# A change to a kernel

A Trainium2 kernel in raw Bass. Each change is traced through the code before it is run; then its result is given, and at the end why.

## The inputs

From the reference program:

~~~python
D_MODEL = 1024
BATCH = 1
SEQ = 256
DEPTH = 2
DEC_BATCH = 8
DEC_SEQ = 1
PAST_LEN = 1024
PAGE_SIZE = 128
BRANCH_W = D_MODEL // 2
HEAD_DIM = 64
ROPE_THETA = 500000.0
EPS = 1e-6
NEG = -1e30
FORCE = 1e9
Q_BLOCK = 128
HG_HEADS = 4
HG_K = BRANCH_W // HG_HEADS
HG_V = BRANCH_W // HG_HEADS
HG_CHUNK = 64
DSA_HEADS = BRANCH_W // HEAD_DIM
DSA_KV_HEADS = 2
IDX_HEADS = 8
IDX_DIM = 64
DSA_TOPK = 256
NSA_HEADS = BRANCH_W // HEAD_DIM
NSA_KV_HEADS = 2
CMP_BLOCK = 32
CMP_STRIDE = 16
CMP_HIDDEN = HEAD_DIM
SEL_BLOCK = 64
SEL_TOPN = 16
WINDOW = 512
DSA_KV_W = DSA_KV_HEADS * HEAD_DIM
NSA_KV_W = NSA_KV_HEADS * HEAD_DIM
IN_SPLITS = (
    HG_HEADS * HG_K, HG_HEADS * HG_K, HG_HEADS * HG_V, BRANCH_W,
    DSA_HEADS * HEAD_DIM, DSA_KV_W, DSA_KV_W, IDX_HEADS * IDX_DIM, IDX_DIM, IDX_HEADS, BRANCH_W,
    NSA_HEADS * HEAD_DIM, NSA_KV_W, NSA_KV_W, NSA_KV_W, NSA_KV_W, NSA_KV_W, NSA_KV_W, NSA_HEADS * 3, BRANCH_W,
    D_MODEL, D_MODEL, D_MODEL,
)
def setup_inputs(seed: int = 0) -> dict:
    key = jax.random.key(seed)
    ks = jax.random.split(key, 20)
    nrm = lambda k, shape, scale: scale * jax.random.normal(k, shape, jnp.float32)
    n_pages = PAST_LEN // PAGE_SIZE
    n_used = DEC_BATCH * n_pages
    n_phys = n_used + (n_used + 3) // 4
    page_table = jax.random.permutation(ks[2], n_phys)[:n_used].reshape(DEC_BATCH, n_pages).astype(jnp.int32)
    wc = min(WINDOW, PAST_LEN)
    return {
        'x_prompt': nrm(ks[0], (BATCH, SEQ, D_MODEL), 1.0),
        'x_sample': nrm(ks[1], (DEC_BATCH, DEC_SEQ, D_MODEL), 1.0),
        'cache_kv': nrm(ks[3], (DEPTH, n_phys, PAGE_SIZE, CACHE_W), 1.0),
        'page_table': page_table,
        'state_win': nrm(ks[4], (DEPTH, DEC_BATCH, wc, WIN_W), 1.0),
        'state_hgrn': nrm(ks[5], (DEPTH, DEC_BATCH, HG_HEADS, HG_K, HG_V), 0.3),
        'norm_g': 1.0 + nrm(ks[6], (DEPTH, D_MODEL), 0.02),
        'w_in': nrm(ks[7], (DEPTH, D_MODEL, IN_COLS), D_MODEL ** -0.5),
        'hgrn_lb_logits': nrm(ks[8], (DEPTH, HG_HEADS * HG_K), 0.5),
        'hgrn_onorm_g': 1.0 + nrm(ks[9], (DEPTH, HG_HEADS * HG_V), 0.02),
        'dsa_qk_norm_g': 1.0 + nrm(ks[10], (DEPTH, 2, HEAD_DIM), 0.02),
        'dsa_idx_k_norm_g': 1.0 + nrm(ks[11], (DEPTH, IDX_DIM), 0.02),
        'nsa_qk_norm_g': 1.0 + nrm(ks[12], (DEPTH, 4, HEAD_DIM), 0.02),
        'nsa_cmp_pe': nrm(ks[13], (DEPTH, 2, CMP_BLOCK, HEAD_DIM), 0.1),
        'nsa_cmp_w1': nrm(ks[14], (DEPTH, 2, CMP_BLOCK * HEAD_DIM, CMP_HIDDEN), (CMP_BLOCK * HEAD_DIM) ** -0.5),
        'nsa_cmp_b1': nrm(ks[15], (DEPTH, 2, CMP_HIDDEN), 0.01),
        'nsa_cmp_w2': nrm(ks[16], (DEPTH, 2, CMP_HIDDEN, HEAD_DIM), CMP_HIDDEN ** -0.5),
        'w_branch': nrm(ks[17], (DEPTH, 3, BRANCH_W, D_MODEL), BRANCH_W ** -0.5),
        'w_out': nrm(ks[18], (DEPTH, D_MODEL, D_MODEL), D_MODEL ** -0.5),
    }
def setup_inputs(seed=0):
    import zlib
    import numpy as np
    out = dict(_drawn_inputs(seed))
    spreads = {}
    factors = {'hgrn_onorm_g': 5.776,
     'dsa_qk_norm_g': 7.088,
     'dsa_idx_k_norm_g': 6.094,
     'nsa_qk_norm_g': 4.405,
     'nsa_cmp_pe': 5.228,
     'nsa_cmp_b1': 43.758}
    for name, (base, spread) in spreads.items():
        noise = np.random.default_rng([zlib.crc32(name.encode()), seed]).standard_normal(out[name].shape)
        drawn = base * np.exp(spread * noise) if base else spread * noise
        out[name] = jnp.asarray(drawn.astype(out[name].dtype))
    for name, factor in factors.items():
        out[name] = (out[name] * factor).astype(out[name].dtype)
    return out
~~~

## The kernel

This version passes the check below. Parts that the changes do not touch are left out, as marked.

~~~python
import numpy as np
import concourse.bass as bass
from concourse import mybir
from contextlib import ExitStack
F32 = mybir.dt.float32
I32 = mybir.dt.int32
ALU = mybir.AluOpType
ACT = mybir.ActivationFunctionType
AXX = mybir.AxisListType.X
D = 1024
LP = 256
NS = 8
LT = LP + NS
DEPTH = 2
# ... lines 15 to 18 left out
HD = 64
NH = 8
KD = D // 128
TOPK_P, TOPK_S = 64, 256
CB, CS = 32, 16
# ... lines 24 to 42 left out
NZ = 28
# ... lines 44 to 46 left out
SLABS = [
# ... lines 48 to 69 left out
FRONT = ["iq0", "iq1", "ikw", "dkv", "n1", "n2", "n3", "dq0", "ss k", "dq1", "nq0", "ss dq", "nq1"]
# ... lines 71 to 79 left out
SLAB_OF = {s[0]: s for s in SLABS}
# ... lines 81 to 100 left out
JOB_AT, LAST_JOB, NJOB = {}, {}, 0
# ... lines 102 to 173 left out
def hybrid_step(nc, x_prompt, x_sample, cache_kv, page_table, state_win, state_hgrn, norm_g, w_in,
# ... lines 175 to 178 left out
    with ctx:
        def sb(name, shape, dt=F32):
            return ctx.enter_context(nc.sbuf_tensor(name, shape, dt))
        def sem(name):
            return ctx.enter_context(nc.semaphore(name))
        ctx.enter_context(nc.allow_non_contiguous_dma(reason="gains and biases of a few hundred elements"))
        cst = sb("cst", [128, NCONST])
        xT = sb("xT", [128, KD, LT])
        hT = sb("hT", [128, KD, LT])
        slab = sb("slab", [128, NSLOT, 2048])
        w1 = sb("w1", [128, 2, ST, 128])
        w2 = sb("w2", [HD, 3, 128])
# ... lines 191 to 204 left out
        gx = sb("gx", [128, KD])
        gains = sb("gains", [128, 7])
        small_row = sb("small_row", [128, 128])
        gains_row, norm_row = small_row[64:71, 0:HD], small_row[32:32 + KD, :]
        pe_row = small_row[0:CB, :].rearrange("p (a d) -> p a d", a=2)
        gho = sb("gho", [128, 4])
        peT = sb("peT", [128, 2, CB])
        b1 = sb("b1", [128, 2])
# ... lines 213 to 219 left out
        epsb = sb("epsb", [128, 1])
# ... lines 221 to 223 left out
        def at(off, *shape, rows=128):
            n = int(np.prod(shape))
            assert off + n <= ARENA, (off, shape)
            v = arena[0:rows, off:off + n]
            if len(shape) == 2:
                v = v.rearrange("p (a b) -> p a b", a=shape[0])
            if len(shape) == 3:
                v = v.rearrange("p (a b c) -> p a b c", a=shape[0], b=shape[1])
            if len(shape) == 4:
                v = v.rearrange("p (a b c d) -> p a b c d", a=shape[0], b=shape[1], c=shape[2])
            return v
        Z = at(0, NZ, LT)
# ... lines 236 to 256 left out
        S = at(14112, NS, 4, 128)
# ... lines 258 to 306 left out
        idle = at(30400, LT)
# ... lines 308 to 313 stand in the diff
            return cst[0:rows, o:o + w]
        ident, head_ones, ones = K("ident"), K("head_ones"), K("ones")
        lvl = K("levels").rearrange("p (l t) -> p l t", l=8).bitcast(I32)
        causal = K("causal")
        ps = ctx.enter_context(nc.psum_tensor("ps", [128, 8, 512], F32))
        all_steps = []
        class Steps:
            def __init__(self, name, steps, lead=0):
                self.sem, self.steps, self.done, self.lead = sem(name), list(steps), 0, lead
                self.n = len(self.steps)
                all_steps.append(self)
            def __call__(self, r, step):
                return r * self.n + (self.steps.index(step) + 1 + self.lead * self.n)
            def before(self, r, step):
                assert self.lead
                return r * self.n + (self.steps.index(step) + 1)
            def mark(self, step):
                assert self.steps[self.done % len(self.steps)] == step, (step, self.steps, self.done)
# ... lines 332 to 338 stand in the diff
        page_in = [[sem(f"page_in{i}{e}") for e in range(2)] for i in range(4)]
        win_in, rows_out, hg_out, hs_out, y_out, win_out = ([sem(f"win_in{i}") for i in range(2)], sem("rows_out"), sem("hg_out"), sem("hs_out"), sem("y_out"),
                                                    sem("win_out"))
        init_done, windows = sem("init_done"), sem("windows")
# ... lines 343 to 354 stand in the diff
        y_v = Steps("y_v", ["y 0", "y 1", "ys"])
        grp_a = Steps("grp_a", ["sq k", "rs k", "sq dq", "rs dq", "sq nq", "rs nq"])
# ... lines 357 to 409 left out
        seq_cols = slice(LP, LT)
# ... lines 411 to 461 left out
        def load_index_keys(engine, l, pair, pages):
            u = pair % 2
            engine.wait_ge(skey_p.sem, skey_p(l, f"T {pair - 2}") if pair >= 2 else skey_p.before(l, f"T {pair + 2}"))
# ... lines 465 to 469 left out
        def load_keys(engine, l, s, odd, pages):
            for k in range(4):
                u = s * 4 + k
                pg = page_rows(l, pages[s, 2 * k + odd])
                if s:
                    engine.wait_ge(pg_p.sem, pg_p(l, f"T {u - 4}"))
                    engine.wait_ge(pg_v.sem, pg_v(l, f"D {u - 4}"))
                engine.dma_start(kst[:, u % 4, odd, 0:128], pg[:, 0:128]).then_inc(page_in[u % 4][odd], 16)
                engine.dma_start(kst[:, u % 4, odd, 128:512], pg[:, 320:704]).then_inc(page_in[u % 4][odd], 16)
        def load_values(engine, l, s, odd, pages):
            for k in range(4):
                pg = page_rows(l, pages[s, 2 * k + odd])
                engine.dma_start(V[:, s, 2 * k + odd, :, :], key_and_selected(pg, 128)).then_inc(v_in[odd], 16)
        def first_keys(engine, l, odd, pages):
            engine.wait_ge(at_p.sem, at_p(l, "o 21"))
            load_keys(engine, l, 0, odd, pages)
            load_values(engine, l, 0, odd, pages)
# ... lines 487 to 511 stand in the diff
                    slot = SLOT_AT[name][0]
# ... lines 513 to 515 left out
                    if at_ >= NSLOT:
# ... lines 517 to 519 left out
                        if old in SLAB_OF:
                            sp.wait_ge(proj_ready, l * NJOB + LAST_JOB[old])
# ... lines 522 to 551 left out
                for h in range(4):
                    sp.dma_start(S[:, :, h, :], state_hgrn[l1, :, h].rearrange("a s k v -> k (a s) v")).then_inc(S_in, 16)
                for name in GATES[3:] + STREAM[len(SLABS):len(SLABS) + 3]:
                    send(name)
                for kv in range(2):
                    for k in range(2):
                        sp.dma_start(w1[:, kv, :, k * HD:k * HD + HD],
                                     nsa_cmp_w1[l, kv].rearrange("(k t q) c -> k q t c", k=2, t=ST)[k]).then_inc(w1_in, 16)
# ... lines 560 to 590 left out
                for a in range(2):
                    sp.wait_ge(spill_out[a], l * 16 + 16)
# ... lines 593 to 599 stand in the diff
                sp.wait_ge(y_a.sem, y_a(0, f"y {t}"))
                sp.wait_ge(y_v.sem, y_v(0, f"y {t}"))
                for i in range(2):
                    sp.dma_start(y_prompt[0, i * 128:i * 128 + 128, t * 512:t * 512 + 512], xr[:, i, t * 512:t * 512 + 512]).then_inc(y_out, 16)
            sp.wait_ge(y_v.sem, y_v(0, "ys"))
            sp.dma_start(y_sample.rearrange("s o d -> s (o d)"), xsr).then_inc(y_out, 16)
            sp.wait_ge(y_out, 80)
        @block.gpsimd
        def _(pool):
            nc.gpsimd.memset(w2[:, :, :], 0.0)
# ... lines 610 to 613 left out
            pool.drain().then_inc(init_done, 1)
            pool.wait_ge(pages_in, 16)
            pages = page_numbers(pool, 1)
            for l in range(DEPTH):
                l1 = bass.ds(l, 1)
# ... lines 619 to 625 left out
                for t in range(2):
                    pool.dma_start(one(p_rows[l1, 0, t * 128:t * 128 + 128, :]), row[:, t, :]).then_inc(rows_out, 16)
                    pool.dma_start(one(p_win[l1, 0, t * 128:t * 128 + 128, :]), wrow[:, t, :]).then_inc(rows_out, 16)
                pool.dma_start(one(s_rows[l1, :, 0, :]), row[0:NS, 2, :]).then_inc(rows_out, 16)
                pool.dma_start(one(s_win[l1, :, WIN - 1, :]), wrow[0:NS, 2, :]).then_inc(rows_out, 16)
                pool.dma_start(s_win[l1, :, 0:WIN - 1, :].rearrange("a s w c -> (a s) w c"),
                               state_win[l1, :, 1:WIN, :].rearrange("a s w c -> (a s) w c")).then_inc(win_out, 16)
                pool.wait_ge(hg_a.sem, hg_a(l, "sfin"))
                pool.dma_start(p_hgrn[l1, 0].rearrange("a h k v -> k (a h) v"), cb[:, :, 0:128]).then_inc(hg_out, 16)
                pool.wait_ge(hg_v.sem, hg_v(l, "sn 1"))
                pool.dma_start(s_hgrn[l1].rearrange("a s h k v -> k (a s) h v"), S[:, :, :, :]).then_inc(hs_out, 16)
# ... lines 637 to 674 left out
            pool.wait_ge(rows_out, DEPTH * 96)
            pool.wait_ge(win_out, DEPTH * 16)
            pool.wait_ge(hg_out, DEPTH * 16)
            pool.wait_ge(hs_out, DEPTH * 16)
        def is_T(job):
            return job[0] not in "VS"
        @block.tensor
        def _(pe):
            mm = nc.tensor.matmul
            def keep_busy(bank, n):
                for _ in range(n):
                    mm(ps[:, bank, 0:LT], idle[:, 0:128], idle, start=True, stop=True)
            pe.wait_ge(idle_set, 1)
            keep_busy(5, 9)
# ... lines 689 to 711 stand in the diff
                    slot, use, dmas = SLOT_AT[name]
                    v = slab_view(name)
                    pe.wait_ge(slab_in[slot], (l * SLOT_DMAS[slot] + dmas) * 16)
                    jobs = SLAB_OF[name][2]
                    for j, job in enumerate(jobs):
# ... lines 717 to 728 stand in the diff
                        elif job[0] == "S":
                            heads = [slab_view(f"hi{i // 2}")[:, :, 128 * (i % 2):128 * (i % 2) + 128] for i in range(4)]
                            for k in range(KD):
                                for i in range(4):
                                    last = mm(ps[eight[i], n % 2, 0:128], hT[:, k, seq_cols], heads[i][:, k, :], start=(k == 0), stop=(k == KD - 1))
                            last.then_inc(proj_ready, 1)
                        else:
                            o, width = job[2], job[3]
# ... lines 737 to 740 left out
                            last.then_inc(proj_ready, 1)
                            if job[1] == "hv":
                                continue
                            pe.wait_ge(proj_free, l * NJOB + (n + 2))
                            for k in range(KD):
                                last = mm(ps[0:NS, (n + 1) % 2, 0:width], hT[:, k, seq_cols], v[:, k, o:o + width],
                                          start=(k == 0), stop=(k == KD - 1))
                            last.then_inc(proj_ready, 1)
                def group(step):
                    name = step[3:]
                    z, n, _, _ = GROUPS[name]
# ... lines 752 to 758 stand in the diff
                    last.then_inc(grp_p.sem, grp_p.mark(f"ss {name}"))
                for name in FRONT:
                    if name in SLAB_OF:
# ... lines 762 to 922 left out
                def outer(i):
                    for h in range(4):
                        last = mm(ps[:, (2, 3, 6, 7)[h], :], HK[eight[h], :], VD[eight[h], 4 * i:4 * i + 4, :], start=True, stop=True)
                    last.then_inc(hg_p.sem, hg_p.mark(f"kv {i}"))
# ... lines 927 to 929 left out
                nc.tensor.transpose(ps[:, 4, all4], od[all4], ident[all4, all4]).then_inc(hg_p.sem, hg_p.mark("odT"))
# ... lines 931 to 933 left out
                pe.wait_ge(hg_a.sem, hg_a(l, "sq"))
# ... lines 935 to 983 left out
                pe.wait_ge(w1_in, l * 64 + 64)
                for kv in range(2):
                    for t in range(ST):
                        last = mm(ps[:, kv, 0:2 * NPB + 2], w1[:, kv, t, :], XP[:, kv, t, :], start=(t == 0), stop=(t == ST - 1))
                    last.then_inc(cp_p.sem, cp_p.mark(f"h {kv}"))
# ... lines 989 to 994 stand in the diff
                pe.wait_ge(cp_a.sem, cp_a(l, "hid 1"))
                for g in range(2):
                    last = mm(ps[0:NCP, 5, g * HD:(g + 1) * HD], hidP[:, 1, g * NPB:g * NPB + NCP], w2[:, 2, 0:HD], start=True, stop=True)
# ... lines 998 to 1000 left out
                for t in range(2):
                    for h in (0, 4, 1, 5, 2, 6, 3, 7):
                        r, j = halves[h // 4], h % 4
                        last = mm(ps[:, 4 + 2 * (h // 4) + t, j * NCP:j * NCP + NCP], Z[r, Z_NQ + j, t * 128:t * 128 + 128], ckP[r, 0:NCP], start=True, stop=True)
# ... lines 1005 to 1049 left out
                def compress(s, part):
# ... lines 1051 to 1054 left out
                    kv = part // 2
# ... lines 1056 to 1108 left out
                nc.tensor.transpose(ps[0:NCS, 4, 0:ROWS], sc4[0:ROWS, 0:NCS], ident[0:ROWS, 0:ROWS]).then_inc(dc_p.sem, dc_p.mark("t cmp"))
# ... lines 1110 to 1126 left out
                nc.tensor.transpose(ps[0:NS, 4, 384:448], dr[0:ROWS, 32:32 + NS], ident[0:ROWS, 0:ROWS]).then_inc(dc_p.sem, dc_p.mark("PT"))
# ... lines 1128 to 1148 left out
                pe.wait_ge(dc_v.sem, dc_v(l, "scaled"))
# ... lines 1150 to 1167 left out
                                last = mm(ps[:, d % 4, 0:LT], v[:, j, dd * 128:dd * 128 + 128], Y[:, a, j, :], start=(j == 0), stop=(j == 3))
                            last.then_inc(ga_p.sem, ga_p.mark(f"b {a} {d}"))
# ... lines 1170 to 1176 stand in the diff
                    last.then_inc(y_p.sem, y_p.mark(f"y {k}"))
# ... lines 1178 to 1184 stand in the diff
                    if ends and d >= 2:
# ... lines 1186 to 1198 stand in the diff
        IW_SCALE = NH ** -0.5 * HD ** -0.5
        taken = float(np.float32(TAKEN))
        @block.scalar
        def _(act):
            A = nc.scalar.activation
            def copy(out, in_, scale=1.0):
                return A(out, in_, ACT.Copy, scale=scale)
            def silu_gates(a):
                y = Y[:, a].rearrange("p a j t -> p (a j t)")
# ... lines 1208 to 1222 stand in the diff
                def evacuate(name, only=None):
                    for j, job in enumerate(SLAB_OF[name][2]):
                        if only not in (None, j):
                            continue
                        n = JOB_AT[name, j]
                        act.wait_ge(proj_ready, l * NJOB + (n + 1))
                        src = ps[0:min(job[3], 128), n % 2, 0:LT]
                        if job[0] == "F":
                            A(fT[:, job[1], :], src, ACT.Sigmoid)
                            A(kT[:, job[1], :], src, ACT.Sigmoid, scale=-1.0).then_inc(proj_free, 1)
                            continue
                        if job[0] == "S":
                            for i in range(4):
                                last = copy(HVs[eight[i], :], ps[eight[i], n % 2, 0:128])
                            last.then_inc(proj_free, 1)
                            continue
                        if name == "ikw":
# ... lines 1240 to 1243 left out
                            copy(Z[0:56, Z_IW, :], ps[HD:120, n % 2, 0:LT]).then_inc(proj_free, 1)
                            continue
                        if job[0] == "Y":
                            copy(Y[:, job[1] // 4, job[1] % 4, :], src).then_inc(proj_free, 1)
                            continue
                        if job[1] in SQUARES and job[0] == "T":
                            b, i, group = SQUARES[job[1]]
                            copy(Z[:, job[1], :], src)
                            A(SQ[b][:, i, :], src, ACT.Square).then_inc(proj_free, 1)
                            if job[1] == (Z_NWK if group == "k" else GROUPS[group][0] + 3):
                                act.drain().then_inc(grp_a.sem, grp_a.mark(f"sq {group}"))
                            continue
                        if job[0] == "T":
                            A(Z[0:job[3], job[1], :], src, ACT.Silu if name[:2] == "hq" else ACT.Copy).then_inc(proj_free, 1)
                            continue
                        dst = {"rows": row, "win": wrow, "hv": HV}[job[1]]
                        w, o = job[3], job[4]
                        copy(dst[:, 0:2, o:o + w], ps[:, n % 2, :].rearrange("p (t c) -> p t c", t=2)[:, :, 0:w]).then_inc(proj_free, 1)
                        if job[1] == "hv":
                            continue
                        act.wait_ge(proj_ready, l * NJOB + (n + 2))
                        copy(dst[0:NS, 2, o:o + w], ps[0:NS, (n + 1) % 2, 0:w]).then_inc(proj_free, 1)
                def roots(name):
                    n = GROUPS[name][1]
                    act.wait_ge(grp_p.sem, grp_p(l, f"ss {name}"))
                    act.wait_ge(grp_v.sem, grp_v(l, f"zr {BEFORE[name]}"))
# ... lines 1270 to 1276 stand in the diff
                        roots(name[3:])
# ... lines 1278 to 1281 left out
                for t in range(3):
                    n = 128 if t < 2 else NS
                    b = 2 + 2 * t
                    copy(row[0:n, t, 0:448], ps[0:n, b, 0:448])
                    copy(row[0:n, t, 448:832], ps[0:n, b + 1, 0:384])
# ... lines 1287 to 1290 left out
                copy(iwP, ps[:, 2, 0:2 * NH].rearrange("p (t h) -> p t h", t=2), IW_SCALE).then_inc(pidx_a.sem, pidx_a.mark("iw"))
# ... lines 1292 to 1296 left out
                def relus(n):
# ... lines 1298 to 1300 left out
                    A(RL[:, n % 2, :], ps[:, 4 + n % 2, 0:384], ACT.Relu).then_inc(pidx_a.sem, pidx_a.mark(f"relu {n}"))
# ... lines 1302 to 1320 left out
                A(D_, fT[:, :, 0:LP], ACT.Ln).then_inc(hg_a.sem, hg_a.mark("ln"))
# ... lines 1322 to 1325 left out
                A(E_, E_, ACT.Exp).then_inc(hg_a.sem, hg_a.mark("e 0"))
                evacuate("hi1", 0)
                act.wait_ge(skey_p.sem, skey_p(l, "dot 3"))
                A(RI, ps[:, 6, :], ACT.Relu).then_inc(sidx_a.sem, sidx_a.mark("relu"))
# ... lines 1330 to 1332 left out
                def take(bank, func=ACT.Copy):
                    n = next(mixes)
                    act.wait_ge(mx_p.sem, mx_p(l, f"m {n}"))
                    A(mix_at[n], ps[:, bank, 0:LT], func).then_inc(mx_a.sem, mx_a.mark(f"m {n}"))
                for i in range(1, 9):
                    act.wait_ge(hg_v.sem, hg_v(l, f"d {i}"))
                    A(DE[i % 2], DE[i % 2], ACT.Exp).then_inc(hg_a.sem, hg_a.mark(f"e {i}"))
                    evacuate(*next(gates))
                act.wait_ge(hg_p.sem, hg_p(l, "a 7"))
                copy(AT[:, 2, :, :], ps[:, 6, :].rearrange("p (h t) -> p h t", h=4)).then_inc(hg_a.sem, hg_a.mark("far"))
# ... lines 1343 to 1349 left out
                copy(M_[:, 1, :].rearrange("p (b c) -> p b c", b=2), ps[:, 2:4, :]).then_inc(hg_a.sem, hg_a.mark("kfT"))
                act.wait_ge(hg_p.sem, hg_p(l, "kd"))
                copy(HK[all4], ps[all4, 5, 0:128]).then_inc(hg_a.sem, hg_a.mark("kd"))
                evacuate(*next(gates))
                act.wait_ge(hg_p.sem, hg_p(l, "sfin"))
                copy(cb[:, :, 0:128], ps[:, 4, :].rearrange("p (h v) -> p h v", h=4)).then_inc(hg_a.sem, hg_a.mark("sfin"))
# ... lines 1356 to 1359 left out
                copy(od[all4], ps[all4, 5, 128:256]).then_inc(hg_a.sem, hg_a.mark("od"))
                act.wait_ge(hg_p.sem, hg_p(l, "odT"))
                copy(HO[:, :, seq_cols], ps[:, 4, 0:128].rearrange("p (h s) -> p h s", h=4)[:, :, 0:NS]).then_inc(hg_a.sem, hg_a.mark("odT"))
                act.drain()
                A(HSQ, HO.rearrange("p h t -> p (h t)"), ACT.Square).then_inc(hg_a.sem, hg_a.mark("sq"))
# ... lines 1365 to 1430 left out
                def shift(s):
                    act.wait_ge(dc_p.sem, dc_p(l, f"h {s}"))
                    copy(hbd, ps[HD:128, 6 + s % 2, 0:256].rearrange("p (x n) -> p x n", x=4)[:, :, 1:]).then_inc(dc_a.sem, dc_a.mark(f"hb {s}"))
                def hidden(s):
                    act.wait_ge(dc_v.sem, dc_v(l, f"sum {s}"))
# ... lines 1436 to 1438 left out
                def take_compressed(s):
                    act.wait_ge(dc_p.sem, dc_p(l, f"w {s}"))
                    copy(ckd[:, s, :], ps[:, 6 + s % 2, 256:256 + NCS])
                    copy(CV[0:NCS, s, :], ps[0:NCS, 6 + s % 2, 320:448]).then_inc(dc_a.sem, dc_a.mark(f"c {s}"))
# ... lines 1443 to 1477 left out
                copy(PTc[0:NCS, :], ps[0:NCS, 4, 0:ROWS]).then_inc(dc_a.sem, dc_a.mark("t cmp"))
# ... lines 1479 to 1493 left out
                for a in range(3):
# ... lines 1495 to 1499 left out
                    A(x, x, ACT.Sigmoid).then_inc(ga_a.sem, ga_a.mark(f"sg {a}"))
                take(3, ACT.Sigmoid)
                take(5, ACT.Sigmoid)
            for t in range(2):
                act.wait_ge(y_p.sem, y_p(0, f"y {4 * t + 3}"))
                copy(xr[:, 0, t * 512:t * 512 + 512], ps[:, 4 + t, :]).then_inc(y_a.sem, y_a.mark(f"y {t}"))
        @block.vector
        def _(ve):
            TT, TS, STT, TC = nc.vector.tensor_tensor, nc.vector.tensor_scalar, nc.vector.scalar_tensor_tensor, nc.vector.tensor_copy
# ... lines 1509 to 1513 left out
            ve.memset(epsb[:, :], EPS)
            ve.memset(lbl[:, DEPTH, :], 0.0)
# ... lines 1516 to 1518 left out
            ve.memset(tkv[:, :], 0.0)
# ... lines 1520 to 1536 stand in the diff
                RED(st[:, 0:4], lbl[:, 0:DEPTH, :].rearrange("p l h -> p h l"), AXX, ALU.max)
                ve.drain()
                TT(lbl[:, 0:DEPTH, :], lbl[:, 0:DEPTH, :], st[:, 0:4].unsqueeze(1).to_broadcast([128, DEPTH, 4]), ALU.subtract).then_inc(lb_v, 1)
                ve.wait_ge(lb_a, 1)
                RED(st[:, 0:4], lbl[:, 0:DEPTH, :].rearrange("p l h -> p h l"), AXX, ALU.add)
                ve.drain()
                nc.vector.reciprocal(st[:, 4:8], st[:, 0:4])
                ve.drain()
# ... lines 1545 to 1554 stand in the diff
                    z, n, normed, cols = GROUPS[name]
                    x = Z[:, z:z + n, :]
                    if normed:
                        ve.wait_ge(grp_a.sem, grp_a(l, f"rs {name}"))
                        for i in range(n):
# ... lines 1560 to 1567 stand in the diff
                    TT(T2[:, 0:n, :], T2[:, 0:n, :], sinb(n), ALU.mult)
                    ve.drain()
# ... lines 1570 to 1574 left out
                for g, h in enumerate(halves):
                    hh = slice(4 * g, 4 * g + 4)
# ... lines 1577 to 1690 left out
                def sort_pairs():
                    r, x, o = slice(0, 64 + NS), sorted_, pairs_
                    d = NQ // 2
                    while d:
                        xs, os = (v[r].rearrange("p (n z d) -> p n z d", z=2, d=d) for v in (x, o))
# ... lines 1696 to 1767 left out
                TT(FQ[:, :, 0:ROWS:NS + 1], Z[:, Z_HQ:Z_HQ + 4, seq_cols], fT[:, :, seq_cols], ALU.mult).then_inc(hg_v.sem, hg_v.mark("fq"))
                TT(VD[all4], HVs[all4].unsqueeze(1).to_broadcast([96 + NS, NS, 128]),
                   K("own_32")[all4].unsqueeze(2).to_broadcast([96 + NS, NS, 128]), ALU.mult).then_inc(hg_v.sem, hg_v.mark("vd"))
# ... lines 1771 to 1775 left out
                for i in range(2):
                    ve.wait_ge(hg_p.sem, hg_p(l, f"kv {i}"))
# ... lines 1778 to 1801 left out
                def normalised(a):
                    for t, g in GH:
# ... lines 1804 to 1808 left out
                        TT(x, x, st[:, 16 + c:20 + c].unsqueeze(2).to_broadcast([128, 4, n]), ALU.mult)
# ... lines 1810 to 1815 stand in the diff
                ve.drain()
# ... lines 1817 to 1827 left out
                for kv in range(2):
                    ve.wait_ge(cp_a.sem, cp_a(l, f"hb {kv}"))
                    TT(hS[:, kv, 0:2 * NPB + 1], ps[0:HD, kv, 0:2 * NPB + 1], hB[:, kv, 1:2 * NPB + 2], ALU.add)
                    ve.drain()
                    TT(hbias[0:HD, kv:kv + 1], hS[:, kv, 2 * NPB:2 * NPB + 1], b1[0:HD, kv:kv + 1], ALU.add)\
                        .then_inc(cp_v.sem, cp_v.mark(f"sum {kv}"))
# ... lines 1834 to 1843 left out
                TT(scb, scb, st[:, 0:16].unsqueeze(2).to_broadcast([128, 16, NCP]), ALU.subtract).then_inc(cp_v.sem, cp_v.mark("s"))
# ... lines 1845 to 1876 left out
                def join(s):
                    ve.wait_ge(dc_a.sem, dc_a(l, f"hb {s}"))
                    TT(hsd, ps[0:HD, 6 + s % 2, 0:256].rearrange("p (x n) -> p x n", x=4)[:, :, 0:NCS], hbd, ALU.add).then_inc(dc_v.sem, dc_v.mark(f"sum {s}"))
                for w in range(NU):
# ... lines 1881 to 1891 left out
                    last.then_inc(pg_v.sem, pg_v.mark(f"D {w}"))
# ... lines 1893 to 1934 left out
                TS(c4, c4, c40, None, ALU.mult).then_inc(dc_v.sem, dc_v.mark("n cmp"))
# ... lines 1936 to 1941 left out
                TC(d17, ps[lo, 3, 0:NSEL]).then_inc(dc_v.sem, dc_v.mark("imp"))
# ... lines 1943 to 1977 left out
                ve.drain().then_inc(dc_v.sem, dc_v.mark("scaled"))
# ... lines 1979 to 2007 left out
                        ve.drain().then_inc(ga_v.sem, ga_v.mark(f"b {a} {d}"))
# ... lines 2009 to 2016 stand in the diff
                        TC(xr[:, 1, t * 512:t * 512 + 512], ps[:, 6 + t, :]).then_inc(y_v.sem, y_v.mark(f"y {t}"))
                    ve.wait_ge(y_p.sem, y_p(0, "ys"))
                    TC(xsr.rearrange("p (b c) -> p b c", b=2), ps[0:NS, 0:2, :]).then_inc(y_v.sem, y_v.mark("ys"))
                TT(lb[:, :], lb[:, :], lbl[:, bass.ds(l + 1, 1), :].rearrange("p a h -> p (a h)"), ALU.add)
                ve.drain()
                TS(lb1[:, :], lb[:, :], -1.0, 1.0, ALU.mult, ALU.add)
# ... lines 2023 to 2048 left out
~~~

## The check

Each version is built for the chip and then run in the instruction-level simulator with its race detector on. The run must end, and the outputs must be finite and agree with the reference within bounds. A version can fail by a data race, a semaphore race, a deadlock, NaN or inf, wrong values, a read of memory that it has not written, or a refusal by the build. The simulator fills memory that was never written with NaN and refuses most reads of bytes that still belong to an earlier tile.

## Change 1, to the kernel above

~~~diff
--- before.py
+++ after.py
@@ -308,6 +308,8 @@
         xr = at(24000, 2, D)
         xsr = at(26048, D)[0:NS]
         SQX = at(18208, KD, LT)
+        XG = at(10656, KD, LT)
+        IQ_BANKS = (5, 6, 2, 3)
         rstd = at(23500, LT)
         def K(name, rows=128):
             o, w = CONST[name]
@@ -332,7 +334,7 @@
                 self.done += 1
                 return 1
         consts_in, x_in, pages_in, small_in = sem("consts_in"), sem("x_in"), sem("pages_in"), sem("small_in")
-        w1_in = sem("w1_in")
+        w1_in, rest_in = sem("w1_in"), sem("rest_in")
         S_in, gsel_in, v_in = sem("S_in"), sem("gsel_in"), [sem(f"v_in{i}") for i in range(2)]
         slab_in = [sem(f"slab_in{i}") for i in range(NSLOT)]
         ik_in = [[sem(f"ik_in{u}{i}") for i in range(2)] for u in range(2)]
@@ -343,12 +345,15 @@
         x_ready = sem("x_ready")
         first_in, lb_in = sem("first_in"), sem("lb_in")
         idle_set = sem("idle_set")
-        nx_p = Steps("nx_p", [f"xT {k}" for k in range(KD)])
+        nx_p = Steps("nx_p", ["xs"] + [f"xT {k}" for k in range(KD)])
+        x0_a = Steps("x0_a", [f"x {k}" for k in range(KD)])
         nx_v = Steps("nx_v", [f"x {k}" for k in range(KD)])
         lb_v, lb_a = sem("lb_v"), sem("lb_a")
         proj_ready, proj_free = sem("proj_ready"), sem("proj_free")
         norm_a = Steps("norm_a", [f"sq {k}" for k in range(KD)] + ["rstd"])
-        norm_v = Steps("norm_v", ["small"] + [f"hT {k}" for k in range(KD)])
+        norm_v = Steps("norm_v", ["sum"] + [f"hT {k}" for k in range(KD)])
+        xg_v = Steps("xg_v", [f"g {k}" for k in range(KD)])
+        iq_v = Steps("iq_v", [f"q {n}" for n in range(4)])
         norm_p = Steps("norm_p", ["small", "sum"])
         y_p = Steps("y_p", [f"y {k}" for k in range(KD)] + ["ys"])
         y_a = Steps("y_a", ["y 0", "y 1"])
@@ -487,25 +492,23 @@
         def window_values(engine, l, s):
             sw = state_win[l, s].rearrange("(t p) c -> p t c", t=4)
             engine.dma_start(Vw[:, s, :, :], sw[:, :, 128:256]).then_inc(v_in[1], 16)
+        def small_loads(engine, l):
+            l1 = bass.ds(l, 1)
+            engine.dma_start(norm_row, norm_g[l1, :].rearrange("a (k p) -> (a k) p", k=KD)).then_inc(small_in, 16)
+            engine.dma_start(gains_row[0:2, :], dsa_qk_norm_g[l1].rearrange("a g d -> (a g) d")).then_inc(small_in, 16)
+            engine.dma_start(gains_row[2:3, :], dsa_idx_k_norm_g[l1]).then_inc(small_in, 16)
+            engine.dma_start(gains_row[3:7, :], nsa_qk_norm_g[l1].rearrange("a g d -> (a g) d")).then_inc(small_in, 16)
+            engine.dma_start(pe_row, nsa_cmp_pe[l1].rearrange("a k s d -> s (a k) d")).then_inc(small_in, 16)
+            engine.dma_start(gho[:, :], hgrn_onorm_g[l1, :].rearrange("a (h v) -> v (a h)", h=4)).then_inc(rest_in, 16)
+            engine.dma_start(b1[0:HD, :], nsa_cmp_b1[l1].rearrange("a k d -> d (a k)")).then_inc(rest_in, 16)
+            for i, (kv, c) in enumerate(((0, 0), (0, HD), (1, 0))):
+                engine.dma_start(w2[:, i, c:c + HD], nsa_cmp_w2[l, kv]).then_inc(rest_in, 16)
         @block.sync
         def _(sp):
             sp.dma_start(cst[:, 0:NFIRST], const[:, 0:NFIRST]).then_inc(first_in, 16)
             for t in range(2):
                 sp.dma_start(xr[:, t, :], x_prompt[0, t * 128:t * 128 + 128]).then_inc(x_in, 16)
             sp.dma_start(xsr, x_sample.rearrange("s o d -> s (o d)")).then_inc(x_in, 16)
-            def small_loads(l):
-                l1 = bass.ds(l, 1)
-                sp.dma_start(norm_row, norm_g[l1, :].rearrange("a (k p) -> (a k) p", k=KD)).then_inc(small_in, 16)
-                sp.dma_start(gho[:, :], hgrn_onorm_g[l1, :].rearrange("a (h v) -> v (a h)", h=4)).then_inc(small_in, 16)
-                sp.dma_start(gains_row[0:2, :], dsa_qk_norm_g[l1].rearrange("a g d -> (a g) d")).then_inc(small_in, 16)
-                sp.dma_start(gains_row[2:3, :], dsa_idx_k_norm_g[l1]).then_inc(small_in, 16)
-                sp.dma_start(gains_row[3:7, :], nsa_qk_norm_g[l1].rearrange("a g d -> (a g) d")).then_inc(small_in, 16)
-                sp.dma_start(pe_row, nsa_cmp_pe[l1].rearrange("a k s d -> s (a k) d")).then_inc(small_in, 16)
-                sp.dma_start(b1[0:HD, :], nsa_cmp_b1[l1].rearrange("a k d -> d (a k)")).then_inc(small_in, 16)
-                for i, (kv, c) in enumerate(((0, 0), (0, HD), (1, 0))):
-                    sp.dma_start(w2[:, i, c:c + HD], nsa_cmp_w2[l, kv]).then_inc(small_in, 16)
-            sp.wait_ge(init_done, 2)
-            small_loads(0)
             for l in range(DEPTH):
                 l1 = bass.ds(l, 1)
                 def send(name):
@@ -593,7 +596,7 @@
                     sp.wait_ge(dx_p.sem, dx_p(l, "x 0"))
                     sp.dma_start(sig[a], spill[a]).then_inc(back_in[a], 16)
                 if l + 1 < DEPTH:
-                    small_loads(l + 1)
+                    small_loads(sp, l + 1)
                 for name in STREAM[STREAM.index("b10"):]:
                     send(name)
             for t in range(2):
@@ -689,23 +692,21 @@
             pe.wait_ge(first_in, 16)
             pe.wait_ge(init_done, 2)
             def small_transposes(l):
-                pe.wait_ge(small_in, l * 160 + 160)
-                nc.tensor.transpose(ps[:, 7, 0:71], small_row[0:71, :], ident[0:71, 0:71]).then_inc(norm_p.sem, norm_p.mark("small"))
-            def sum_squares(l, k):
-                pe.wait_ge(norm_a.sem, norm_a(l, f"sq {k}"))
-                last = mm(ps[:, 6, 0:LT], ones, SQX[:, k, :], start=(k == 0), stop=(k == KD - 1))
-                if k == KD - 1:
-                    last.then_inc(norm_p.sem, norm_p.mark("sum"))
+                pe.wait_ge(small_in, l * 80 + 80)
+                nc.tensor.transpose(ps[:, 7, 384:455], small_row[0:71, :], ident[0:71, 0:71]).then_inc(norm_p.sem, norm_p.mark("small"))
+            def sum_squares(l):
+                pe.wait_ge(norm_v.sem, norm_v(l, "sum"))
+                mm(ps[:, 7, 0:LT], ones, SQX[:, 0, :], start=True, stop=True).then_inc(norm_p.sem, norm_p.mark("sum"))
+            small_transposes(0)
             pe.wait_ge(x_in, 48)
             for k in range(KD):
-                c = slice(k * 128, k * 128 + 128)
+                last = nc.tensor.transpose(ps[:, 4, k * NS:k * NS + NS], xsr[:, k * 128:k * 128 + 128], ident[0:NS, 0:NS])
+            last.then_inc(nx_p.sem, nx_p.mark("xs"))
+            for k in range(KD):
                 for t in range(2):
-                    nc.tensor.transpose(ps[:, k, t * 128:t * 128 + 128], xr[:, t, c], ident)
-                nc.tensor.transpose(ps[:, k, LP:LT], xsr[:, c], ident[0:NS, 0:NS]).then_inc(nx_p.sem, nx_p.mark(f"xT {k}"))
-            pe.wait_ge(nx_v.sem, nx_v(0, f"x {KD - 1}"))
-            small_transposes(0)
-            for k in range(KD):
-                sum_squares(0, k)
+                    o = (k % 2) * LP + t * 128
+                    last = nc.tensor.transpose(ps[:, k // 2, o:o + 128], xr[:, t, k * 128:k * 128 + 128], ident)
+                last.then_inc(nx_p.sem, nx_p.mark(f"xT {k}"))
             pe.sem_inc(skey_p.sem, skey_p.n)
             for l in range(DEPTH):
                 def project(name, only=None):
@@ -717,12 +718,23 @@
                         if only not in (None, j):
                             continue
                         n = JOB_AT[name, j]
+                        if n < 4:
+                            if n >= 2:
+                                pe.wait_ge(x0_a.sem, x0_a(0, f"x {2 * n + 1}"))
+                            if n >= 2 and l:
+                                pe.wait_ge(nx_v.sem, nx_v(l - 1, f"x {4 + n}"))
+                            for k in range(KD):
+                                if n == 0:
+                                    pe.wait_ge(xg_v.sem, xg_v(l, f"g {k}"))
+                                if n == 1 and k == 3:
+                                    sum_squares(l)
+                                last = mm(ps[:, IQ_BANKS[n], 0:LT], v[:, k, job[2]:job[2] + 128], XG[:, k, :], start=(k == 0), stop=(k == KD - 1))
+                            last.then_inc(proj_ready, 1)
+                            continue
                         pe.wait_ge(proj_free, l * NJOB + (n + 1))
                         if is_T(job):
                             for k in range(KD):
-                                if n == 0:
-                                    if k == 0:
-                                        keep_busy(5, 7)
+                                if n == 4:
                                     pe.wait_ge(norm_v.sem, norm_v(l, f"hT {k}"))
                                 last = mm(ps[0:job[3], n % 2, 0:LT], v[:, k, job[2]:job[2] + job[3]], hT[:, k, :], start=(k == 0), stop=(k == KD - 1))
                             last.then_inc(proj_ready, 1)
@@ -752,7 +764,8 @@
                     pe.wait_ge(grp_a.sem, grp_a(l, f"sq {name}"))
                     if name != "k":
                         pe.wait_ge(grp_a.sem, grp_a(l, f"rs {BEFORE[name]}"))
-                    elif l == 0:
+                    else:
+                        pe.wait_ge(iq_v.sem, iq_v(l, "q 3"))
                         pe.wait_ge(consts_in, 16)
                     for i in range(n):
                         last = mm(ps[:, 2 + i, 0:LT], head_ones, SQ[SQUARES[z][0]][:, i, :], start=True, stop=True)
@@ -989,6 +1002,7 @@
                 mix(2)
                 pe.wait_ge(at_v.sem, at_v(l, "ev 21"))
                 pe.wait_ge(cp_a.sem, cp_a(l, "hid 0"))
+                pe.wait_ge(rest_in, l * 80 + 80)
                 for g in range(2):
                     last = mm(ps[:, 4, 0:NCP], w2[:, g, :], hidP[:, 0, g * NPB:g * NPB + NCP], start=(g == 0), stop=(g == 1))
                 last.then_inc(cp_p.sem, cp_p.mark("out 0"))
@@ -1170,7 +1184,7 @@
                 pe.wait_ge(ga_v.sem, ga_v(l, "b 2 7"))
                 ends = l == DEPTH - 1
                 def rows_again(k):
-                    pe.wait_ge(nx_v.sem, nx_v(l + 1, f"x {k}"))
+                    pe.wait_ge(nx_v.sem, nx_v(l, f"x {k}"))
                     c = slice((k % 4) * 128, (k % 4) * 128 + 128)
                     for t in range(2):
                         last = nc.tensor.transpose(ps[:, 4 + 2 * t + k // 4, c], xT[:, k, t * 128:t * 128 + 128], ident)
@@ -1178,7 +1192,7 @@
                 for d in range(KD):
                     v = arrived(f"o{d // 2}")
                     if d >= 4:
-                        pe.wait_ge(nx_v.sem, nx_v(l + 1, f"x {d - 4}"))
+                        pe.wait_ge(nx_v.sem, nx_v(l, f"x {d - 4}"))
                     for k in range(KD):
                         last = mm(ps[:, d % 4, 0:LT], v[:, k, (d % 2) * 128:(d % 2) * 128 + 128], mT[:, k, :], start=(k == 0), stop=(k == KD - 1))
                     last.then_inc(ga_p.sem, ga_p.mark(f"o {d}"))
@@ -1186,13 +1200,9 @@
                         rows_again(d - 2)
                     if not ends and d == 1:
                         small_transposes(l + 1)
-                    if not ends and d >= 2:
-                        sum_squares(l + 1, d - 2)
-                for k in (KD - 2, KD - 1):
-                    if ends:
-                        rows_again(k)
-                    else:
-                        sum_squares(l + 1, k)
+                if ends:
+                    rows_again(KD - 2)
+                    rows_again(KD - 1)
             for k in range(KD):
                 last = nc.tensor.transpose(ps[0:NS, k // 4, (k % 4) * 128:(k % 4) * 128 + 128], xT[:, k, seq_cols], ident)
             last.then_inc(y_p.sem, y_p.mark("ys"))
@@ -1208,15 +1218,25 @@
                 A(y, y, ACT.Silu)
             act.sem_inc(proj_free, 2)
             act.wait_ge(init_done, 2)
+            small_loads(nc.scalar, 0)
             for l in range(DEPTH):
                 A(spare[:, :], epsb[:, :], ACT.Ln)
+                if l == 0:
+                    act.wait_ge(nx_p.sem, nx_p(0, "xs"))
+                    copy(xT[:, :, seq_cols], ps[:, 4, 0:KD * NS].rearrange("p (k s) -> p k s", k=KD))
                 for k in range(KD):
-                    act.wait_ge(nx_v.sem, nx_v(l, f"x {k}"))
+                    if l == 0:
+                        act.wait_ge(nx_p.sem, nx_p(0, f"xT {k}"))
+                        copy(xT[:, k, 0:LP], ps[:, k // 2, (k % 2) * LP:(k % 2) * LP + LP]).then_inc(x0_a.sem, x0_a.mark(f"x {k}"))
+                        act.drain()
+                    else:
+                        act.wait_ge(nx_v.sem, nx_v(l - 1, f"x {k}"))
                     A(SQX[:, k, :], xT[:, k, :], ACT.Square).then_inc(norm_a.sem, norm_a.mark(f"sq {k}"))
                 act.wait_ge(norm_p.sem, norm_p(l, "sum"))
-                A(rstd, ps[:, 6, 0:LT], ACT.Ln, scale=1.0 / D, bias=epsb[:, :])
+                A(rstd, ps[:, 7, 0:LT], ACT.Ln, scale=1.0 / D, bias=epsb[:, :])
                 act.drain()
                 A(rstd, rstd, ACT.Exp, scale=-0.5).then_inc(norm_a.sem, norm_a.mark("rstd"))
+                act.sem_inc(proj_free, 4)
                 if l == 0:
                     act.wait_ge(lb_v, 1)
                     A(lbl[:, 0:DEPTH, :], lbl[:, 0:DEPTH, :], ACT.Exp).then_inc(lb_a, 1)
@@ -1270,7 +1290,7 @@
                     A(T1[:, 0:n, :], ps[:, 2:2 + n, 0:LT], ACT.Ln, bias=epsb[:, :])
                     act.drain()
                     A(T1[:, 0:n, :], T1[:, 0:n, :], ACT.Exp, scale=-0.5).then_inc(grp_a.sem, grp_a.mark(f"rs {name}"))
-                for name in FRONT:
+                for name in FRONT[2:]:
                     if name in SLAB_OF:
                         evacuate(name)
                     elif name[:2] == "ss":
@@ -1520,17 +1540,23 @@
             for q, h in enumerate(quarter):
                 ve.memset(sgn[h, :], -1.0 if q in (1, 2) else 1.0)
             ve.drain().then_inc(init_done, 1)
-            for k in range(KD):
-                ve.wait_ge(nx_p.sem, nx_p(0, f"xT {k}"))
-                TC(xT[:, k, :], ps[:, k, 0:LT]).then_inc(nx_v.sem, nx_v.mark(f"x {k}"))
             def small(l):
                 ve.wait_ge(norm_p.sem, norm_p(l, "small"))
-                TC(gx[:, :], ps[:, 7, 32:32 + KD])
+                TC(gx[:, :], ps[:, 7, 416:416 + KD])
                 for h in halves:
-                    TC(gains[h, :], ps[0:HD, 7, 64:71])
+                    TC(gains[h, :], ps[0:HD, 7, 448:455])
                     for a, r in enumerate(halves):
-                        TC(peT[h, a, :], ps[r, 7, 0:CB])
-                ve.drain().then_inc(norm_v.sem, norm_v.mark("small"))
+                        TC(peT[h, a, :], ps[r, 7, 384:384 + CB])
+                ve.drain()
+            def weighted(l, k):
+                TS(XG[:, k, :], xT[:, k, :], gx[:, k:k + 1], None, ALU.mult).then_inc(xg_v.sem, xg_v.mark(f"g {k}"))
+            def square_added(l, k):
+                ve.wait_ge(norm_a.sem, norm_a(l, f"sq {k}"))
+                last = TT(SQX[:, 0, :], SQX[:, 0, :], SQX[:, k, :], ALU.add)
+                if k == KD - 1:
+                    last.then_inc(norm_v.sem, norm_v.mark("sum"))
+                else:
+                    ve.drain()
             def lower_bounds():
                 ve.wait_ge(lb_in, 32)
                 ve.wait_ge(consts_in, 16)
@@ -1545,10 +1571,27 @@
                 TT(lbl[:, 0:DEPTH, :], lbl[:, 0:DEPTH, :], st[:, 4:8].unsqueeze(1).to_broadcast([128, DEPTH, 4]), ALU.mult)
                 ve.drain().then_inc(x_ready, 1)
             small(0)
+            ve.wait_ge(nx_p.sem, nx_p(0, "xs"))
+            TT(XG[:, :, seq_cols], ps[:, 4, 0:KD * NS].rearrange("p (k s) -> p k s", k=KD), gx[:, :].unsqueeze(2).to_broadcast([128, KD, NS]), ALU.mult)
+            for k in range(KD):
+                ve.wait_ge(nx_p.sem, nx_p(0, f"xT {k}"))
+                TS(XG[:, k, 0:LP], ps[:, k // 2, (k % 2) * LP:(k % 2) * LP + LP], gx[:, k:k + 1], None, ALU.mult)\
+                    .then_inc(xg_v.sem, xg_v.mark(f"g {k}"))
+            for k in range(1, KD):
+                square_added(0, k)
             for l in range(DEPTH):
+                def scaled(n):
+                    name, j = ("iq0", "iq1")[n // 2], n % 2
+                    ve.wait_ge(proj_ready, l * NJOB + (n + 1))
+                    TT(Z[:, SLAB_OF[name][2][j][1], :], ps[:, IQ_BANKS[n], 0:LT], rstd, ALU.mult).then_inc(iq_v.sem, iq_v.mark(f"q {n}"))
                 ve.wait_ge(norm_a.sem, norm_a(l, "rstd"))
+                scaled(0)
+                scaled(1)
                 for k in range(KD):
                     STT(hT[:, k, :], xT[:, k, :], gx[:, k:k + 1], rstd, ALU.mult, ALU.mult).then_inc(norm_v.sem, norm_v.mark(f"hT {k}"))
+                scaled(2)
+                scaled(3)
+                ve.drain()
                 if l == 0:
                     lower_bounds()
                 for name in ("iq", "k", "dq", "nq"):
@@ -1560,8 +1603,6 @@
                             c = cols[i]
                             STT(Z[:, z + i, :], Z[:, z + i, :], gains[:, c:c + 1], T1[:, i, :], ALU.mult, ALU.mult)
                         ve.drain()
-                    else:
-                        ve.wait_ge(proj_free, l * NJOB + JOB_AT["iq1", 1] + 3)
                     nc.vector.stream_shuffle(T2[:, 0:n, :], x, ROTATED)
                     TT(T1[:, 0:n, :], x, cosb(n), ALU.mult)
                     ve.drain()
@@ -1810,6 +1851,7 @@
                         ve.drain().then_inc(at_v.sem, at_v.mark(f"n {a}{t}{g}"))
                 masked(0, 0)
                 ve.wait_ge(hg_a.sem, hg_a(l, "rs"))
+                ve.wait_ge(rest_in, l * 80 + 80)
                 rs = HSQ.rearrange("p (h t) -> p h t", h=4)
                 for h in range(4):
                     STT(HO[:, h, :], HO[:, h, :], gho[:, h:h + 1], rs[:, h, :], ALU.mult, ALU.mult)
@@ -2009,8 +2051,15 @@
                 for d in range(KD):
                     ve.wait_ge(ga_p.sem, ga_p(l, f"o {d}"))
                     TT(xT[:, d, :], xT[:, d, :], ps[:, d % 4, 0:LT], ALU.add).then_inc(nx_v.sem, nx_v.mark(f"x {d}"))
-                    if d == 2 and l + 1 < DEPTH:
-                        small(l + 1)
+                    if l + 1 < DEPTH and d >= 2:
+                        if d == 2:
+                            small(l + 1)
+                        ve.drain()
+                        for k in range(3) if d == 2 else [d]:
+                            weighted(l + 1, k)
+                        square_added(l + 1, d - 1)
+                if l + 1 < DEPTH:
+                    square_added(l + 1, KD - 1)
                 if l == DEPTH - 1:
                     for t in range(2):
                         ve.wait_ge(y_p.sem, y_p(0, f"y {4 * t + 3}"))
~~~

### Trace

1. The hunks, in order.
- Views: `XG = at(10656, KD, LT)` (2112 words, 10656 to 12768) and `IQ_BANKS = (5, 6, 2, 3)`.
- Semaphores: `rest_in`, `x0_a`, `xg_v` and `iq_v` are new. `nx_p` gains "xs", and `norm_v` trades "small" for "sum".
- `small_loads` takes an engine. Five loads count on `small_in` and five on `rest_in`. Layer 0 goes out on the scalar queue, layer 1 on sync.
- PE start: the small transpose goes to bank 7 columns 384:455, "xs" to bank 4 columns 0:64, and x transposes to bank `k // 2`, half `k % 2`.
- PE `project`: jobs 0 to 3 use XG and banks 5, 6, 2, 3, and the square sum goes to bank 7 inside job 1.
- PE later: group "k" waits on `iq_v`, `rest_in` is waited on before w2, and `nx_v` rounds shift by one.
- ACT: copies x to xT in layer 0, squares, adds 4 to `proj_free`, and evacuates `FRONT[2:]`.
- DVE: fills XG, adds the squares, and scales jobs 0 to 3 into Z. The `rest_in` wait precedes gho.

2. Small loads. `small_in` gets 5*16 = 80 per layer, and PE waits for `l * 80 + 80`. `rest_in` gets gho, b1 and three w2 loads, also 80. DVE waits for it before its gho line, and the b1 read in "sum kv" comes later on DVE. PE waits before `w2[:, g, :]`. ACT starts the layer 0 loads after `init_done` 2, so the pool's w2 memset comes first. Closed.

3. Small transpose offsets. Row 32 lands at 384+32 = 416, read as `416:416 + KD`. Row 64 lands at 448, read as `448:455`. pe rows 0:32 are read at `384:384 + CB`. The later sum writes 0:264 of bank 7 with `start=True`, which by the Trainium skill's PSUM page clears bits, not data. It also waits for `norm_v` "sum", after DVE's `small` and its drain. Both offsets and order hold.

4. Step counts. `norm_v` marks sum, hT 0..7 in layer 0, then sum at the end of layer 0 for round 1, then hT again. `norm_p` alternates small, sum, small, sum. `xg_v` gets 8 marks before the loop and 8 at the end of layer 0: k = 0, 1, 2 at d=2, then 3 to 7. `square_added(1, k)` runs k=1 at d=2, k=6 at d=7, then k=7. `nx_v` has rounds 0 and 1 only. ACT in layer 1 waits on `nx_v(0, ...)`, and the last `rows_again` on `nx_v(1, ...)`. All agree.

5. `proj_free`. It starts at 2. Job 4 of layer 0 waits for 5. `act.sem_inc(proj_free, 4)` makes it 6, which covers jobs 4 and 5. Job 6 waits for 7, met by the evacuation of job 4. Layer 1 adds NJOB to both sides. Can the sequencer increment run ahead of the bank 0 and 1 readers? ACT's copies are followed by drains before the increment, and DVE's reads precede `xg_v` g 7, which PE met in job 0. Job 4 also waits for hT. Closed.

6. Deadlock? In layer 0 job 0 needs XG, which needs "xs", the x transposes and `small_transposes(0)`, all issued earlier on PE. The sum in job 1 needs ACT's squares, which need only x. DVE's `scaled(0)` and `scaled(1)` need rstd and jobs 0 and 1, and `scaled(2)` and `scaled(3)` follow hT. ACT's `lb_v` wait is met by `lower_bounds` after `scaled(3)`. Group "k" needs q 3. In layer 1 PE has issued all o d before job 0. No cycle.

7. Reuse of banks 2 and 3. Job 2 waits for `x0_a` x 5, the last ACT reader of bank 2 (k=4,5), and job 3 for x 7. DVE's readers are covered by g 7. In layer 1 the waits are on x 6 and x 7, the last users of banks 2 and 3. Group "k" writes from bank 2 on only after q 3. Closed.

8. xT and SQX. The seq columns of xT are written by one ACT copy before the k loop, and a drain stands before each `Square`. `square_added(0, 1)` waits for sq 1, so the count also covers sq 0, and drains separate the running additions into `SQX[:, 0, :]`. DVE's hT reads xT after rstd. Ordered.

9. Operands. `TS(XG..., ps..., gx...)` and the "xs" `TT` each have one PSUM tensor and one SBUF operand, as the skill allows. The transposes write fp32. Legal.

10. x transposes in layer 0, by bank. For k=0 PE writes bank 0 columns 0:256 and increments `nx_p` to 2. For k=1 it writes bank 0 columns 256:512 with no wait at all. From count 2 on, ACT runs `copy(xT[:, 0, 0:LP], ps[:, 0, 0:256])` and DVE runs `TS(XG[:, 0, 0:LP], ps[:, 0, 0:256], ...)`. Does anything keep PE from writing k=1 while they read? The PE loop holds only the two transposes and the increment. Nothing does. The bytes are disjoint, but bank and partitions are the same. The removed form gave each k its own bank, with DVE as the only reader.

11. Reader against reader. ACT and DVE both wait on `nx_p` "xT k" and then read the same 256 columns of bank `k // 2`. On "xs" both read bank 4 columns 0:64. Does any semaphore stand between them? ACT waits for `nx_p` only, and DVE for `nx_p` only (`square_added` comes after the whole XG loop). The Trainium skill's PSUM page says that any two of TensorE, ScalarE and VectorE on one bank and quadrant at once raise a collision, two reads included, with disjoint columns no excuse. By bytes, two reads are no race, so this fault exists only if banks are checked.

12. A middle trip and the last. k=4 and k=5 share bank 2: PE writes k=5 into 256:512 while ACT and DVE may read k=4. At k=7 PE is done, but ACT and DVE may both read bank 3. If DVE is held by `small(0)`, ACT alone is still exposed to PE's odd k writes, since ACT waits only for `nx_p`. PE may run ahead, so timing can separate some pairs, but nothing orders them.

13. Other places. `rstd` is read by ACT from bank 7 after the sum, and PE does not return to that bank nearby. `scaled(0)` on bank 5 runs beside PE on bank 6 or 2, which are separate. The `y 0` and `y 1` copies at the end of the kernel keep ACT on banks 4 and 5 and DVE on 6 and 7. What else occupies words 10656 to 12768 near the end of layer 0 stands in omitted lines, so that overlay cannot be decided.

14. Weighing. Counts, offsets, bank reuse and byte-level order hold. The fault found is the unordered sharing of banks 0 to 4 by PE, ACT and DVE at the start of layer 0, met before anything else. If the detector orders PSUM by bank, it reports there. If it looks at bytes only, the version likely passes, the remaining risk being XG's overlay. The forecast is a PSUM bank conflict in the first transposes.

Verdict before the run: it fails with a data race (chance of passing: 42 in 100).

### Result

The version failed with a data race.

~~~text
PsumBankConflict: PSUM bank conflict (core 0): Activation READ(ps) and the earlier DVE READ(ps) both use PSUM bank 4, partitions 0-31, and nothing orders them: the earlier instruction is DVE instruction #19 and engine Activation is only synchronized with DVE instructions through #11.
Prior Instruction I-10269 : DVE TensorTensor wait:S[nx_p]>=1 out=[dt.float32@arena_set+10912:[[30680, 128], [264, 8], [1, 8]]] in=[dt.float32@ps_set+2048:[[4096, 128], [1, 64]], dt.float32@gx_set:[[8, 128], [1, 8], [0, 8]]] op=AluOpType.mult 
Current Instruction I-8930 : ACT Activation wait:S[nx_p]>=1 out=[dt.float32@xT_set+256:[[2112, 128], [264, 8], [1, 8]]] in=[dt.float32@ps_set+2048:[[4096, 128], [1, 64]], 0, 1, 0] func=ActivationFunctionType.Copy 
~~~

## Trying a fix

Step 11 found this. The Activation READ of `ps` bank 4 and DVE TensorTensor #19 both wait only for `nx_p` >= 1; Activation is synchronized through DVE #11. Steps 10 and 12 name the same slip in banks 0 to 3, PE's odd `k` writes included, so those are mended too.

~~~diff
--- before.py
+++ after.py
@@ -708,4 +708,5 @@
                     last = nc.tensor.transpose(ps[:, k // 2, o:o + 128], xr[:, t, k * 128:k * 128 + 128], ident)
                 last.then_inc(nx_p.sem, nx_p.mark(f"xT {k}"))
+            pe.wait_ge(x0_a.sem, x0_a(0, f"x {KD - 1}"))
             pe.sem_inc(skey_p.sem, skey_p.n)
             for l in range(DEPTH):
@@ -1227,5 +1228,5 @@
                 for k in range(KD):
                     if l == 0:
-                        act.wait_ge(nx_p.sem, nx_p(0, f"xT {k}"))
+                        act.wait_ge(nx_p.sem, nx_p(0, f"xT {k | 1}"))
                         copy(xT[:, k, 0:LP], ps[:, k // 2, (k % 2) * LP:(k % 2) * LP + LP]).then_inc(x0_a.sem, x0_a.mark(f"x {k}"))
                         act.drain()
@@ -1572,10 +1573,7 @@
                 ve.drain().then_inc(x_ready, 1)
             small(0)
-            ve.wait_ge(nx_p.sem, nx_p(0, "xs"))
-            TT(XG[:, :, seq_cols], ps[:, 4, 0:KD * NS].rearrange("p (k s) -> p k s", k=KD), gx[:, :].unsqueeze(2).to_broadcast([128, KD, NS]), ALU.mult)
             for k in range(KD):
-                ve.wait_ge(nx_p.sem, nx_p(0, f"xT {k}"))
-                TS(XG[:, k, 0:LP], ps[:, k // 2, (k % 2) * LP:(k % 2) * LP + LP], gx[:, k:k + 1], None, ALU.mult)\
-                    .then_inc(xg_v.sem, xg_v.mark(f"g {k}"))
+                ve.wait_ge(x0_a.sem, x0_a(0, f"x {k}"))
+                weighted(0, k)
             for k in range(1, KD):
                 square_added(0, k)
~~~

DVE now takes XG from `xT` after `x0_a`, so ACT alone reads banks 0 to 4, and `k | 1` makes each pair of transposes finish first. Counts of `xg_v` and `nx_p` stay. PE's added wait restores the order before the `skey_p` credit that the removed `nx_v` wait gave `xr`; ACT needs nothing from PE after it. The remaining risk is XG's overlay at 10656 and other bank pairs in lines left out, which the first fault may have hidden. Chance of passing: 66 in 100.

The patched version passed the check.

The patched version passed; it was not run on a chip. `weighted(0, k)` and `k | 1` cure the fault, and DVE no longer reads a chunk in PSUM beside ACT: it waits for ACT's copy and reads `xT`, which ACT may square at the same time. The wait for `x0_a` x 7 adds more order than the fault needs: job 0 can no longer start while ACT still copies. Its purpose, guarding `xr` before the `skey_p` credit, guesses at left-out lines. No run tested a hunk alone.

## Why change 1 failed

The deciding rule comes from the message and from the Trainium skill's PSUM page: two engines must not use one bank and quadrant at once, two reads included, and a common wait on the producer orders neither reader. Before the change each k had its own bank, with DVE as its only reader. A chip would be harmed if the reads overlap: the skill page measured ScalarE-read with VectorE-read as a collision with mostly wrong data.

The trace in hindsight. The forecast was right. Step 11 decided it: it names the two bank 4 reads on "xs" and finds only `nx_p` before each.

Step 11 is false in "this fault exists only if banks are checked": the skill page measured read against read as a hardware error, whatever a checker looks at.

Step 8 is false in "a drain stands before each `Square`": the drain is in the `l == 0` branch only; layer 1 has the `nx_v` wait.

Step 14 is false in "banks 0 to 4 by PE, ACT and DVE": PE shares banks 0 to 3; its bank 4 writes precede the "xs" increment.

The result settles that banks are checked for reads. The PE conflict of steps 10 and 12 is not in the message, and the patched version orders it too, so no run shows it alone. Step 13's overlay rested on left-out lines; the patched version keeps `XG` at 10656 and passed the check.

To carry over. When a change lets a second engine read a PSUM bank and quadrant that another engine already reads, look for a semaphore or a chain of them that orders the two readers, since a common wait on the producer orders neither and two reads of one bank and quadrant still collide.
